# A change to a kernel

A Trainium2 kernel in raw Bass. Each change is traced through the code before it is run; then its result is given, and at the end why.

## The inputs

From the reference program:

~~~python
D_MODEL = 1024
BATCH = 1
SEQ = 512
DEPTH = 2
EPS = 1e-6
GRID_W = 64
POOL_WINDOWS = (2, 4, 8, 16)
N_POOL_GROUPS = 4
POOL_GROUP_DIM = D_MODEL // 8
POOL_DIM = N_POOL_GROUPS * POOL_GROUP_DIM
ATT_HEADS = 8
ATT_KV_HEADS = 2
ATT_HEAD_DIM = D_MODEL // 16
ATT_Q_DIM = ATT_HEADS * ATT_HEAD_DIM
ATT_KV_DIM = ATT_KV_HEADS * ATT_HEAD_DIM
Q_BLOCK = 128
ROPE_THETA = 10000.0
EVEN_IN_DIM = POOL_DIM + ATT_Q_DIM + 2 * ATT_KV_DIM
EVEN_MIX_DIM = POOL_DIM + ATT_Q_DIM
MLSTM_HEADS = 8
MLSTM_QK_DIM = D_MODEL // 16
MLSTM_V_DIM = D_MODEL // 8
MLSTM_QK_WIDTH = MLSTM_HEADS * MLSTM_QK_DIM
MLSTM_V_WIDTH = MLSTM_HEADS * MLSTM_V_DIM
N_GATES = 4 * MLSTM_HEADS
ODD_IN_DIM = 2 * MLSTM_QK_WIDTH + 2 * MLSTM_V_WIDTH + N_GATES
CONV_K = 5
CHUNK = 128
FFN_HIDDEN = -(-8 * D_MODEL // (3 * 256)) * 256
DEPTH_2 = 1
CHUNK_2 = 64
N_MEM = 256
MEM_HEADS = 4
MEM_HEAD_DIM = D_MODEL // MEM_HEADS
MIX_WIDTH = D_MODEL
HG_WIDTH = MIX_WIDTH // 2
HG_HEADS = 4
SB_HEADS = 8
SB_BLOCK = 128
def setup_inputs(seed=0):
    out = dict(first_inputs(seed))
    for name, value in second_inputs(seed + 1).items():
        if name != "x":
            out[name + "_2"] = value
    return out
def setup_inputs(seed=0):
    import zlib
    import numpy as np
    out = dict(_drawn_inputs(seed))
    spreads = {}
    factors = {'ev_b_pool': 4.911,
     'ev_q_gain': 8.0,
     'ev_k_gain': 8.0,
     'od_conv_b': 8.0,
     'ffn1_norm_2': 8.0,
     'mix_norm_2': 4.08,
     'hg_gnorm_2': 8.0,
     'sb_gnorm_2': 45.242,
     'mem_q_norm_2': 8.0,
     'mem_kv_norm_2': 8.0,
     'ffn2_norm_2': 25.141}
    for name, (base, spread) in spreads.items():
        noise = np.random.default_rng([zlib.crc32(name.encode()), seed]).standard_normal(out[name].shape)
        drawn = base * np.exp(spread * noise) if base else spread * noise
        out[name] = __import__('jax').numpy.asarray(drawn.astype(out[name].dtype))
    for name, factor in factors.items():
        out[name] = (out[name] * factor).astype(out[name].dtype)
    return out
~~~

## The kernel

This version passes the check below. Parts that the changes do not touch are left out, as marked.

~~~python
from contextlib import ExitStack, contextmanager
import numpy as np
import concourse.bass as bass
from concourse import mybir
ALU = mybir.AluOpType
ACT = mybir.ActivationFunctionType
AX = mybir.AxisListType
F32 = mybir.dt.float32
F32R = mybir.dt.float32r
I32 = mybir.dt.int32
P = 128
D = 1024
S = 512
KC = D // P
TB = S // P
FF = 2816
FB = FF // P
N_MEM = 256
# ... lines 19 to 22 left out
ADA_UNITS = 2 * 3 * KC
# ... lines 24 to 54 left out
LEVELS = 7
MIX_TABLES = (LEVELS + 1) * P + S
class Steps:
    def __init__(self, eng, sem):
        self.eng, self.sem, self.n, self.loop = eng, sem, 0, 0
    def add(self, ins):
        ins.then_inc(self.sem, 1)
        self.n += 1
    def settle(self):
        self.eng.wait_ge(self.sem, self.loop + self.n)
    def link(self, ins):
        self.add(ins)
        self.settle()
def program(nc, xT, memT, stream, params, tables, even_tables, mix_tables, w_pool, outT):
    ctx = ExitStack()
    with ctx:
# ... lines 71 to 77 left out
        h_hi = place("h_hi", [P, KC, S], F32R)
        h_lo = place("h_lo", [P, KC, S], F32R)
# ... lines 80 to 87 left out
        small = place("small", [P, 512])
# ... lines 89 to 92 left out
        def area(start, *shape):
            n = int(np.prod(shape))
            assert start + n <= WORK, (start, shape)
            v = work[:, start:start + n]
            if len(shape) == 2:
                v = v.rearrange("p (a b) -> p a b", a=shape[0])
            if len(shape) == 3:
                v = v.rearrange("p (a b c) -> p a b c", a=shape[0], b=shape[1])
            return v
# ... lines 102 to 105 left out
        bank = ctx.enter_context(nc.psum_tensor("bank", [P, 8, 512], F32))
# ... lines 107 to 111 left out
        ident, ones = table("ident"), table("ones")
        eps = col("eps")
        sems = {}
        def sem(name):
            assert name not in sems, name
            sems[name] = ctx.enter_context(nc.semaphore(name))
            return sems[name]
        setup_loaded = sem("setup_loaded")
        even_loaded = sem("even_loaded")
        mix_loaded = sem("mix_loaded")
        mem_loaded = sem("mem_loaded")
# ... lines 123 to 125 left out
        lo_split = sem("lo_split")
        unit_used = sem("unit_used")
        x_ready = sem("x_ready")
        stored = sem("stored")
        def slot(m):
            return m % 2
        def split_hi(act, m, i=0):
            act.wait_ge(landed[slot(m)], 16 * ((ADA_UNITS + m) // 2 + 1) + 16 * i)
            if m >= 2:
                act.wait_ge(unit_used, m - 1 + 2 * i)
            nc.scalar.activation(w_hi[:, slot(m), :], raw[:, slot(m), :], ACT.Copy).then_inc(hi_split, 1)
        def split_lo(dve, m, i=0):
            dve.wait_ge(hi_split, m + 1 + 2 * i)
            nc.vector.tensor_tensor(w_lo[:, slot(m), :], raw[:, slot(m), :], w_hi[:, slot(m), :],
                                    ALU.subtract).then_inc(lo_split, 1)
        def split_next_hi(act, m, i=0):
            if m + 2 < n_units:
                split_hi(act, m + 2, i)
        def split_next_lo(dve, m, i=0):
            if m + 2 < n_units:
                split_lo(dve, m + 2, i)
        def three_passes(out, stationary, moving, first, last):
            nc.tensor.matmul(out, stationary[0], moving[0], start=first, stop=False)
            nc.tensor.matmul(out, stationary[0], moving[1], start=False, stop=False)
            return nc.tensor.matmul(out, stationary[1], moving[0], start=False, stop=last)
        def unit_cols(m):
            return [w[:, slot(m), :].rearrange("p (k n) -> p k n", k=KC) for w in (w_hi, w_lo)]
        def features(pe, m, block, out, wait_chunk=None, src=None, i=0):
            hh, hl = src or (h_hi, h_lo)
            wh, wl = unit_cols(m)
            c0 = block * P
            for k in range(KC):
                if wait_chunk:
                    wait_chunk(pe, k)
# ... lines 160 to 165 stand in the diff
            for t in range(blocks):
                r = slice(t * P, t * P + P)
                for k in range(KC):
                    last = three_passes(out[:, t, :], (hh[:, k, r], hl[:, k, r]),
                                        (wh[:, k, c0:c0 + n], wl[:, k, c0:c0 + n]), k == 0, k == KC - 1)
            return last
        def two_banks(m, blocks=TB, n=256):
            b = 2 * slot(m)
            return bank[:, b:b + 2, :].rearrange("p a n -> p (a n)")[:, 0:blocks * n].rearrange(
                "p (t n) -> p t n", t=blocks)
        class Conditioning:
# ... lines 177 to 185 left out
            def vector(self, dve, st):
                dve.wait_ge(setup_loaded, 48)
                dve.wait_ge(self.silu_done, 1)
                def pair_of_thirds(i, first):
                    for r in range(2):
                        for k in range(KC):
# ... lines 192 to 198 left out
                            else:
                                dve.wait_ge(ada_used, n + 2 * KC * i)
                                ins = nc.vector.scalar_tensor_tensor(self.acc[:, r, :], raw[:, n % 2, :],
# ... lines 202 to 214 left out
            def tensor(self, pe):
                pe.wait_ge(setup_loaded, 48)
                for q in range(6):
                    pe.wait_ge(ada_used, KC * (q + 1))
                    for b in range(16):
                        last = nc.tensor.matmul(bank[:, 0, 16 * q + b:16 * q + b + 1],
                                                self.acc[:, q % 2, b * P:b * P + P], ones[:, 0:1],
                                                start=True, stop=True)
                    last.then_inc(self.summed, 1)
# ... lines 224 to 252 stand in the diff
                for k in range(KC):
# ... lines 254 to 288 stand in the diff
                    dve.wait_ge(unit_used, m + 1)
                    for b in range(2):
# ... lines 291 to 306 stand in the diff
        gated = sem("gated")
        g_hi_done = sem("g_hi_done")
        g_ready = sem("g_ready")
        down_block = sem("down_block")
        class FeedForward:
            silu, gu = area(2 * FB * S, 2, S), area(2 * FB * S + 2 * S, 2, S)
            def __init__(self, name, gate, norm):
                self.m0, self.gate, self.norm = FIRST_UNIT[name], gate, norm
                self.md = self.m0 + FB
                self.j0 = FB * ffns[0]
                self.f = ffns[0]
# ... lines 318 to 323 stand in the diff
                    act.wait_ge(unit_used, m + 1 + 2 * i)
                    nc.scalar.activation(self.silu[:, r, :], bank[:, b, :], ACT.Silu).then_inc(silu_done, 1)
                    act.wait_ge(gated, self.j0 + r + 1 + 2 * i)
                    nc.scalar.activation(g_hi[:, bass.ds(2 * i + r, 1), :], self.gu[:, r:r + 1, :],
                                         ACT.Copy).then_inc(g_hi_done, 1)
                    split_next_hi(act, m, i)
                with act.Fori(0, FB // 2) as i:
                    block(0, i)
                    block(1, i)
                def rows(d, i):
                    act.wait_ge(unit_used, self.md + d + 1 + 2 * i)
                    split_next_hi(act, self.md + d, i)
                rows(0, 0)
                with act.Fori(0, 4) as i:
# ... lines 338 to 344 stand in the diff
                    dve.wait_ge(silu_done, self.j0 + r + 1 + 2 * i)
                    nc.vector.tensor_tensor(self.gu[:, r, :], self.silu[:, r, :], bank[:, b + 1, :],
                                            ALU.mult).then_inc(gated, 1)
                    dve.wait_ge(g_hi_done, self.j0 + r + 1 + 2 * i)
                    nc.vector.tensor_tensor(g_lo[:, bass.ds(2 * i + r, 1), :], self.gu[:, r:r + 1, :],
                                            g_hi[:, bass.ds(2 * i + r, 1), :], ALU.subtract).then_inc(g_ready, 1)
                    split_next_lo(dve, m, i)
                with dve.Fori(0, FB // 2) as i:
                    block(0, i)
                    block(1, i)
                split_next_lo(dve, self.md)
# ... lines 356 to 361 stand in the diff
                    else:
# ... lines 363 to 379 stand in the diff
                with pe.Fori(1, FB // 2) as i:
                    block(0, i)
                    block(1, i)
                def rows(d, i, first=False, end=False):
                    m = self.md + d
# ... lines 385 to 393 stand in the diff
                                            (g_hi[:, c, :], g_lo[:, c, :]), first and k == 0, end and k == 1)
# ... lines 395 to 402 stand in the diff
                rows(9, 0)
                rows(10, 0, end=True)
        tails = [0]
        tail_cols = 0
        class ToFeatures:
            def __init__(self, name, rows, first, n, group=None, squares=None, gate=None, gain=None, banks=(4, 5),
                         ready=None):
                self.rows, self.first, self.n, self.group, self.squares = rows, first, n, group, squares
                self.gate, self.gain, self.banks, self.ready = gate, gain, banks, ready
                self.count = TB * n * P // group if group else 0
                self.sq = sem(name + "_sq")
                self.ss = sem(name + "_ss")
                self.root = sem(name + "_root")
                self.rows_ready = sem(name + "_rows_ready")
                self.turned = sem(name + "_turned")
                self.hi = sem(name + "_hi")
                self.lo = sem(name + "_lo")
                self.sums, self.roots, self.inv = (small[:, a:a + self.count] for a in (0, 64, 128))
# ... lines 421 to 424 left out
            def scalar_norm(self, act):
                if self.group:
                    self.ready(act)
                    nc.scalar.activation(self.squares, self.flat(self.rows), ACT.Square).then_inc(self.sq, 1)
                    act.wait_ge(self.ss, 1)
                    nc.scalar.activation(self.roots, self.sums, ACT.Sqrt, bias=eps,
                                         scale=1.0 / self.group).then_inc(self.root, 1)
            def vector_norm(self, dve, st):
                if self.group:
                    dve.wait_ge(self.sq, 1)
                    nc.vector.tensor_reduce(self.sums, self.squares.rearrange("p (a g) -> p a g", g=self.group),
                                            AX.X, ALU.add).then_inc(self.ss, 1)
                    dve.wait_ge(self.root, 1)
# ... lines 438 to 456 left out
            def vector(self, dve, st):
                self.vector_norm(dve, st)
                for b in range(self.n):
# ... lines 460 to 462 left out
                    if self.gain:
                        ins = nc.vector.scalar_tensor_tensor(out, src, self.gain(b), hi, ALU.mult, ALU.subtract)
                    else:
                        ins = nc.vector.tensor_tensor(out, src, hi, ALU.subtract)
# ... lines 467 to 479 left out
            def wait_chunk(self, eng, k):
                if self.first <= k < self.first + self.n:
                    eng.wait_ge(self.lo, k - self.first + 1)
        class Softmax:
            def __init__(self, name, n, keys, scale, scores, values, out, n_out, p, pt, ready):
                self.n, self.keys, self.scale, self.scores, self.values, self.out = n, keys, scale, scores, values, out
                self.n_out, self.p, self.pt, self.ready = n_out, p, pt, ready
                (self.scored, self.max_done, self.p_done, self.turned, self.pt_done, self.summed,
                 self.out_done) = (sem(name + s) for s in ("_scored", "_max_done", "_p_done", "_turned", "_pt_done",
                                                           "_summed", "_out_done"))
                self.mx, self.nm, self.rs, self.rc = (small[:, 192 + 32 * a:224 + 32 * a] for a in range(4))
# ... lines 491 to 550 left out
        class Even:
# ... lines 552 to 559 left out
            sq = area(11264, 5, S)
            qn = area(13824, 5, S)
            counts, cos, sin, wp = (area(16384, 4, S), area(18432, S), area(18944, S), area(19456, 4, P))
            inv, t = area(19968, S), area(20480, 2, S)
            p, pt = area(21504, 2, S), area(22528, 2, S)
            out = area(23552, TB, 4 * P)
            def __init__(self, norm):
# ... lines 567 to 574 left out
                def scores(s):
                    head, t = s // TB, s % TB
                    b, half = head // 2, slice(64 * (head % 2), 64 * (head % 2) + 64)
                    return [(self.qk[half, b, t * P:t * P + P], self.qk[half, 4, :])]
                def values(s, k):
                    half = 64 * ((s // TB) % 2)
# ... lines 581 to 588 left out
            def wait_chunk(self, eng, k):
                if k < 4:
                    eng.wait_ge(self.mix_lo, k + 1)
                else:
                    self.tail.wait_chunk(eng, k)
            def scalar(self, act, st):
# ... lines 595 to 612 left out
                nc.scalar.activation(self.sq.rearrange("p a n -> p (a n)"), self.qk.rearrange("p a n -> p (a n)"),
                                     ACT.Square).then_inc(self.sq_done, 1)
                act.wait_ge(self.ms_mm, 1)
                nc.scalar.activation(self.t[0:16, 0, :], bank[0:16, 4, :], ACT.Sqrt, bias=par[0:16, PCOL["eps"]:PCOL["eps"] + 1],
                                     scale=1.0 / 64).then_inc(self.rooted, 1)
                for g in range(4):
                    act.wait_ge(self.pool_out, g + 1)
                    nc.scalar.activation(h_hi[:, g, :], self.mixed[:, g, :], ACT.Copy).then_inc(self.mix_hi, 1)
                self.softmax.scalar(act, st)
                self.tail.scalar(act, st)
            def vector(self, dve, st):
                for u in range(5):
                    if u == 1:
                        dve.wait_ge(unit_used, self.m0 + 1)
# ... lines 627 to 647 left out
                nc.vector.reciprocal(self.inv[0:16, :], self.t[0:16, 0, :]).then_inc(self.inv_done, 1)
# ... lines 649 to 675 left out
            def tensor(self, pe):
                for u in range(5):
                    m, b = self.m0 + u, 2 * slot(self.m0 + u)
                    pe.wait_ge(lo_split, m + 1)
                    if u >= 2:
# ... lines 681 to 690 stand in the diff
                pair = table("pair_rows")
                for b in range(5):
                    last = nc.tensor.matmul(bank[0:16, 4, :], pair[:, 15 - 2 * b:31 - 2 * b], self.sq[:, b, :],
                                            start=(b == 0), stop=(b == 4))
# ... lines 695 to 700 left out
                pe.wait_ge(self.inv_done, 1)
                def spread(b):
                    if b >= 2:
                        pe.wait_ge(self.normed, b - 1)
                    rows = table("pair_spread")[0:16, b * P:b * P + P]
# ... lines 706 to 719 left out
        class Mlstm:
            R, H, PAD = 40, 8, 4
# ... lines 722 to 730 left out
            md = area(21568, 2, S)
            m = area(22592, S)
            acc = area(23104, 2, S)
            def __init__(self, norm):
                self.norm, self.m0 = norm, FIRST_UNIT["odd_in"]
                (self.s_evac, self.s_sel, self.s_abs, self.s_ln, self.s_em, self.s_em_in, self.s_cols_mm, self.s_cols,
                 self.s_conv, self.s_silu, self.s_scored, self.s_spread, self.s_masked, self.s_weights, self.s_se,
                 self.s_summed, self.s_out) = (
                    sem("mlstm_" + n) for n in ("evac", "sel", "abs", "ln", "em", "em_in", "cols_mm", "cols", "conv",
                                                "silu", "scored", "spread", "masked", "weights", "se", "summed",
                                                "out"))
                self.tail = ToFeatures("mlstm_rows", self.out, 0, 8, group=P, squares=self.squares, gate=self.o,
                                       gain=lambda b: col("head_gain", b), banks=(0, 1),
                                       ready=lambda act: act.wait_ge(self.s_out, 2 * self.H))
                self.gcol, self.emcol = small[:, 320:480], small[:, 160:320]
            def span(self, d, a):
                return (a * P, S) if d == 0 else (0, (a + 1) * P)
            def wait_chunk(self, eng, k):
                self.tail.wait_chunk(eng, k)
            def scalar(self, act, st):
                R = self.R
                for u in range(13):
# ... lines 753 to 772 left out
                    if u == 2:
                        act.wait_ge(self.s_abs, 1)
                        st.link(nc.scalar.activation(self.ex[0:R, :], self.ab[0:R, :], ACT.Exp, scale=-1.0))
                        nc.scalar.activation(self.ln[0:R, :], self.ex[0:R, :], ACT.Ln, bias=1.0).then_inc(self.s_ln, 1)
# ... lines 777 to 779 left out
                    if u == 7:
                        for c in range(8):
                            act.wait_ge(self.s_conv, c + 1)
                            nc.scalar.activation(self.qk[:, c, :], self.acc_of(c), ACT.Silu,
                                                 bias=col("conv_b", c)).then_inc(self.s_silu, 1)
                act.wait_ge(self.s_cols, 1)
                for q in range(2 * self.H):
# ... lines 787 to 791 left out
                    for a in range(TB):
                        lo, hi = self.span(d, a)
                        seg = self.e[:, q % 2, self.SEG[d][a]:self.SEG[d][a] + hi - lo]
                        bias = self.gcol[:, a * R + r:a * R + r + 1]
                        at_ = a * P - lo
                        ins = nc.scalar.activation(seg[:, at_:at_ + P], self.md[:, q % 2, a * P:a * P + P], ACT.Exp,
                                                   bias=bias, scale=-1.0)
                        if hi - lo > P:
                            st.add(ins)
                            rest = (P, hi - lo) if d == 0 else (0, hi - lo - P)
                            ins = nc.scalar.activation(seg[:, rest[0]:rest[1]],
                                                       bank[:, 4 + q % 2, lo + rest[0]:lo + rest[1]], ACT.Exp,
                                                       bias=bias, scale=-1.0)
# ... lines 805 to 811 left out
            def vector(self, dve, st):
                R = self.R
                rows = (slice(0, 8), slice(32, 40))
                for u in range(13):
# ... lines 816 to 850 left out
                    if 1 <= u < 5:
                        dve.wait_ge(self.s_evac, u + 1)
                        for c in (2 * u - 2, 2 * u - 1):
                            acc = self.acc_of(c)
                            for j in range(5):
# ... lines 856 to 859 left out
                                else:
                                    ins = nc.vector.scalar_tensor_tensor(acc, src, w, acc, ALU.mult, ALU.add)
# ... lines 862 to 984 left out
        class Hgrn:
# ... lines 986 to 996 left out
            def __init__(self, norm):
                self.norm, self.m0 = norm, FIRST_UNIT["mix_in"]
                (self.s_evac, self.s_f, self.s_lf, self.s_b, self.s_diff, self.s_e, self.s_kq, self.s_mm, self.s_cp,
                 self.s_summed, self.s_out, self.s_lb) = (
                    sem("hgrn_" + n) for n in ("evac", "f", "lf", "b", "diff", "e", "kq", "mm", "cp", "summed", "out",
                                               "lb"))
                self.tail = ToFeatures("hgrn_rows", self.out, 0, 4, group=P, squares=self.squares, gate=self.gate,
                                       gain=lambda b: col("hg_gnorm", b), banks=(0, 1),
                                       ready=lambda act: act.wait_ge(self.s_out, self.H))
                self.lb, self.one_lb = small[:, 192:196], small[:, 196:200]
                self.lbt = small[:, 200:224]
                self.tot01 = small[:, 224:228]
            def scalar(self, act, st):
# ... lines 1010 to 1030 left out
                for h in range(self.H):
                    bh = self.b[:, h, :]
                    for l in range(self.STEPS):
# ... lines 1034 to 1051 left out
                        for t, (sign, bias) in enumerate(parts):
                            ins = nc.scalar.activation(e[:, t * P:t * P + P], bh[:, t * P:t * P + P], ACT.Exp,
                                                       bias=bias, scale=sign)
# ... lines 1055 to 1066 left out
            def vector(self, dve, st):
# ... lines 1068 to 1078 left out
                dve.wait_ge(mix_loaded, 16)
# ... lines 1080 to 1132 left out
            def keep(self, dve, g):
# ... lines 1134 to 1144 left out
                if l < LEVELS:
                    dve.wait_ge(self.s_cp, h * (self.STEPS + 1) + l + 1)
                    nc.vector.copy_predicated(near, self.masks[:, l:l + 1, :].bitcast(I32).to_broadcast([P, TB, P]),
                                              src.rearrange("p (a t) -> p a t", a=TB)).then_inc(self.s_cp, 1)
                elif l == LEVELS:
                    nc.vector.tensor_copy(far[:, 0:256], src[:, 0:256]).then_inc(self.s_cp, 1)
                else:
                    nc.vector.tensor_copy(far[:, 256:768], src).then_inc(self.s_cp, 1)
            def tensor(self, pe):
                for u in range(14):
                    m, b = self.m0 + u, 2 * slot(self.m0 + u)
# ... lines 1156 to 1163 stand in the diff
                    last.then_inc(unit_used, 1)
                pe.wait_ge(self.s_evac, 14)
                for g in range(self.H * self.STEPS):
                    h, l = g // self.STEPS, g % self.STEPS
# ... lines 1168 to 1209 left out
        class Stick:
# ... lines 1211 to 1218 left out
            def __init__(self, hgrn):
                self.hg = hgrn
                (self.s_z, self.s_abs, self.s_ln, self.s_l, self.s_suf, self.s_x, self.s_nx, self.s_a, self.s_o,
                 self.s_out) = (sem("stick_" + n) for n in ("z", "abs", "ln", "l", "suf", "x", "nx", "a", "o", "out"))
                self.squares = area(6144 + 2048, 2048)
                self.tail = ToFeatures("stick_rows", self.out, 4, 4, group=64, squares=self.squares,
                                       gain=lambda b: col("sb_gnorm", b), banks=(0, 1),
                                       ready=lambda act: act.wait_ge(self.s_out, self.H))
# ... lines 1227 to 1230 left out
            def wait_chunk(self, eng, k):
                self.hg.tail.wait_chunk(eng, k)
                self.tail.wait_chunk(eng, k)
            def tensor(self, pe):
                pe.wait_ge(self.hg.tail.lo, 4)
                for i in range(self.H + 2):
                    h = i
                    if h < self.H:
                        half = slice(64 * (h % 2), 64 * (h % 2) + 64)
# ... lines 1240 to 1271 left out
            def vector(self, dve, st):
                for i in range(self.H + 1):
# ... lines 1274 to 1284 left out
                    if h >= 0:
# ... lines 1286 to 1292 left out
                        for a in range(TB):
                            ins = nc.vector.tensor_tensor(z[:, self.diag(a)], z[:, self.diag(a)], table("neg_strict"),
# ... lines 1295 to 1300 left out
                    if h < self.H:
# ... lines 1302 to 1304 left out
                        for a in range(TB):
                            ins = nc.vector.tensor_tensor(l[:, self.diag(a)], l[:, self.diag(a)], table("strict"),
# ... lines 1307 to 1312 left out
            def scalar(self, act, st):
                for i in range(self.H + 2):
                    h = i
                    if h < self.H:
# ... lines 1317 to 1319 left out
                        nc.scalar.activation(e, e, ACT.Ln, bias=1.0).then_inc(self.s_ln, 1)
# ... lines 1321 to 1326 left out
                        act.wait_ge(self.s_o, h + 1)
                        nc.scalar.activation(self.out[:, :, h * 64:h * 64 + 64],
                                             bank[:, 6 + h % 2, 0:256].rearrange("p (t n) -> p t n", t=TB),
                                             ACT.Copy).then_inc(self.s_out, 1)
# ... lines 1331 to 1336 stand in the diff
            def scalar(self, act, st):
                self.hg.scalar(act, st)
                self.hg.tail.scalar(act, st)
                self.sb.scalar(act, st)
# ... lines 1341 to 1347 left out
        class Memory:
            HEADS = 4
            mt, sq, t = area(8192, KC, N_MEM), area(10240, KC, N_MEM), area(12288, KC, N_MEM)
# ... lines 1351 to 1354 left out
            root, rstd = area(23552, N_MEM), area(23808, N_MEM)
            def __init__(self, norm):
                self.norm, self.m0 = norm, FIRST_UNIT["mem_kv"]
                (self.s_sq, self.s_ms, self.s_root, self.s_scaled, self.s_hi, self.s_lo, self.s_evac) = (
                    sem("mem_" + n) for n in ("sq", "ms", "root", "scaled", "hi", "lo", "evac"))
                def scores(s):
                    h, t = s // TB, s % TB
                    return [(self.q[:, 2 * h + c, t * P:t * P + P], self.kt[:, 2 * h + c, :]) for c in range(2)]
                def values(s, k):
                    h = s // TB
                    return self.v[:, k, 256 * h:256 * h + 256]
                def out(s):
                    h, t = s // TB, s % TB
                    return self.out[:, t, 256 * h:256 * h + 256]
                self.softmax = Softmax("mem", self.HEADS * TB, N_MEM, 256 ** -0.5, scores, values, out, 256, self.p,
                                       self.pt, lambda pe: pe.wait_ge(self.s_evac, 12))
                self.tail = ToFeatures("mem_rows", self.out, 0, KC,
                                       ready=lambda pe: pe.wait_ge(self.softmax.out_done, self.HEADS * TB))
                self.wait_chunk = self.tail.wait_chunk
            def scalar(self, act, st):
                act.wait_ge(mem_loaded, 16)
                nc.scalar.activation(self.sq.rearrange("p a n -> p (a n)"), self.mt.rearrange("p a n -> p (a n)"),
                                     ACT.Square).then_inc(self.s_sq, 1)
                act.wait_ge(self.s_ms, 1)
                nc.scalar.activation(self.root, bank[:, 5, 0:N_MEM], ACT.Sqrt, bias=eps, scale=1.0 / D).then_inc(
# ... lines 1380 to 1397 left out
            def vector(self, dve, st):
                dve.wait_ge(mem_loaded, 16)
# ... lines 1400 to 1412 left out
            def tensor(self, pe):
# ... lines 1414 to 1419 left out
                for u in range(12):
                    m, b = self.m0 + u, 2 * slot(self.m0 + u)
                    pe.wait_ge(lo_split, m + 1)
                    if u >= 2:
                        pe.wait_ge(self.s_evac, u - 1)
                    if u < 4:
                        features(pe, m, 0, bank[:, b, 0:N_MEM], src=(mem_hi, mem_lo))
# ... lines 1427 to 1434 stand in the diff
                self.tail.tensor(pe)
        def shift_of(layer, part):
            return lambda k: mod[:, 48 * layer + 8 * part + k:48 * layer + 8 * part + k + 1]
        def scale_of(layer, part):
            return lambda k: mod1[:, 48 * layer + 8 * part + k:48 * layer + 8 * part + k + 1]
        def gain_of(name):
            return lambda k: col(name, k)
        def constant(name):
            return lambda k: col(name)
        DOWN, OUT = 0, 4
        stages = [Conditioning()]
        def add(stage):
            stages.append(stage)
# ... lines 1448 to 1475 stand in the diff
            for dst, src in ((par, params), (tab, tables)):
                sp.dma_start(dst[:, :], src[:, :]).then_inc(setup_loaded, 16)
            sp.dma_start(x[:, :, :], xT[:, :, :]).then_inc(setup_loaded, 16)
            def load(n, at_unit, r):
                sp.dma_start(raw[:, r, :], stream[at_unit, :, :].rearrange("o p n -> p (o n)")).then_inc(landed[r], 16)
            for n in range(2):
                load(n, slice(n, n + 1), n)
            with sp.Fori(1, ADA_UNITS // 2) as i:
                for r in range(2):
                    sp.wait_ge(ada_used, 2 * i + r - 1)
                    load(r, bass.ds(2 * i + r, 1), r)
            for m in range(2):
                sp.wait_ge(ada_used, ADA_UNITS - 1 + m)
                load(m, slice(ADA_UNITS + m, ADA_UNITS + m + 1), m)
            with sp.Fori(1, n_units // 2) as i:
# ... lines 1491 to 1496 stand in the diff
            sp.wait_ge(stored, 16 * KC)
        @block.gpsimd
        def _(pool):
# ... lines 1500 to 1509 stand in the diff
            for stage in stages:
                stage.scalar(act, st)
        @block.vector
        def _(dve):
            st = Steps(dve, sem("dve_steps"))
            for stage in stages:
                stage.vector(dve, st)
# ... lines 1517 to 1530 left out
def build_stream(i):
# ... lines 1532 to 1534 left out
    even = np.concatenate([w[:, 0:512], heads, w[:, 1024:]], axis=1)
    wo = i["ev_w_out"][0]
    even_out = np.concatenate([wo[0:512], wo[512:].reshape(2, 4, 64, D).transpose(1, 0, 2, 3).reshape(512, D)], axis=0)
    w = i["od_w_in"][0]
    gates = np.concatenate([w[:, 3072:], np.zeros((D, 224), w.dtype)], axis=1)
    odd = np.concatenate([gates, w[:, 0:3072]], axis=1)
    w = i["w_in_2"][0]
    q, f, rest = w[:, 0:512], w[:, 512:1024], w[:, 1024:]
    mix = np.concatenate([f, q, rest], axis=1)
# ... lines 1544 to 1571 left out
def build_tables():
# ... lines 1573 to 1592 left out
    even = np.concatenate([np.tile(np.concatenate(counts)[None, :], (P, 1)), np.cos(ang), sign * np.sin(ang)], axis=1)
# ... lines 1594 to 1599 left out
    mix = np.concatenate([np.asarray(m, f) for m in masks] + [run.astype(f)], axis=1)
    return tables, np.ascontiguousarray(even.astype(f)), np.ascontiguousarray(mix)
def kernel(**inputs):
# ... lines 1603 to 1605 left out
    tables, even_tables, mix_tables = build_tables()
# ... lines 1607 to 1623 left out
~~~

## The check

Each version is built for the chip and then run in the instruction-level simulator with its race detector on. The run must end, and the outputs must be finite and agree with the reference within bounds. A version can fail by a data race, a semaphore race, a deadlock, NaN or inf, wrong values, a read of memory that it has not written, or a refusal by the build. The simulator fills memory that was never written with NaN and refuses most reads of bytes that still belong to an earlier tile.

## Change 1, to the kernel above

~~~diff
--- before.py
+++ after.py
@@ -160,6 +160,15 @@
                 last = three_passes(out, (wh[:, k, c0:c0 + P], wl[:, k, c0:c0 + P]), (hh[:, k, :], hl[:, k, :]),
                                     k == 0, k == KC - 1)
             return last
+        def both_features(pe, m, out, wait_chunk):
+            wh, wl = unit_cols(m)
+            for k in range(KC):
+                wait_chunk(pe, k)
+                for b in range(2):
+                    r = slice(b * P, b * P + P)
+                    last = three_passes(out[:, b, :], (wh[:, k, r], wl[:, k, r]), (h_hi[:, k, :], h_lo[:, k, :]),
+                                        k == 0, k == KC - 1)
+            return last
         def tokens(pe, m, out, blocks=TB, c0=0, n=256, src=None):
             hh, hl = src or (h_hi, h_lo)
             wh, wl = unit_cols(m)
@@ -224,29 +233,46 @@
         norms = [0]
         updates = [0]
         sq_done = sem("sq_done")
+        sq_added = sem("sq_added")
         ms_done = sem("ms_done")
         root_done = sem("root_done")
+        inv_done = sem("inv_done")
+        row_done = sem("row_done")
         scaled = sem("scaled")
         h_hi_done = sem("h_hi_done")
         h_ready = sem("h_ready")
         class Norm:
-            def __init__(self, scale, shift, free_bank, final=False, root_at=24576):
+            ROW = 6
+            root, inv = small[:, 480:480 + TB], small[:, 484:484 + TB]
+            def __init__(self, scale, shift, free_bank, before=None, final=False):
                 self.n, self.scale, self.shift, self.bank, self.final = norms[0], scale, shift, free_bank, final
                 self.version = updates[0]
+                self.late = before.last_unit if before else None
+                if before:
+                    before.after = self
                 norms[0] += 1
                 self.sq, self.t = area(0, KC, S), area(4096, KC, S)
-                self.root, self.rstd = area(root_at, S), area(root_at + S, S)
             def wait_x(self, eng, k):
                 if self.version:
                     eng.wait_ge(x_ready, KC * (self.version - 1) + k + 1)
             def wait_chunk(self, eng, k):
                 eng.wait_ge(h_ready, KC * self.n + k + 1)
+            def square(self, act, k):
+                self.wait_x(act, k)
+                nc.scalar.activation(self.sq[:, k, :], x[:, k, :], ACT.Square).then_inc(sq_done, 1)
+            def gpsimd(self, pool):
+                for k in range(1, KC - 1):
+                    pool.wait_ge(sq_done, KC * self.n + k + 1)
+                    if k > 1:
+                        pool.wait_ge(sq_added, (KC - 2) * self.n + k - 1)
+                    nc.gpsimd.tensor_tensor(self.sq[:, 0, :], self.sq[:, 0, :], self.sq[:, k, :],
+                                            ALU.add).then_inc(sq_added, 1)
             def scalar(self, act, st):
-                for k in range(KC):
-                    self.wait_x(act, k)
-                    nc.scalar.activation(self.sq[:, k, :], x[:, k, :], ACT.Square).then_inc(sq_done, 1)
+                if self.late is None:
+                    for k in range(KC):
+                        self.square(act, k)
                 act.wait_ge(ms_done, self.n + 1)
-                nc.scalar.activation(self.root[:, :], bank[:, self.bank, :], ACT.Sqrt, bias=eps,
+                nc.scalar.activation(self.root, bank[:, self.bank, 0:TB], ACT.Sqrt, bias=eps,
                                      scale=1.0 / D).then_inc(root_done, 1)
                 if self.final:
                     return
@@ -254,35 +280,51 @@
                     act.wait_ge(scaled, KC * self.n + k + 1)
                     nc.scalar.activation(h_hi[:, k, :], self.t[:, k, :], ACT.Identity,
                                          bias=self.shift(k)).then_inc(h_hi_done, 1)
+                    if k == 2 and self.late is not None:
+                        split_next_hi(act, self.late)
             def vector(self, dve, st):
-                self.wait_x(dve, KC - 1)
                 dve.wait_ge(root_done, self.n + 1)
-                st.link(nc.vector.reciprocal(self.rstd[:, :], self.root[:, :]))
+                nc.vector.reciprocal(self.inv, self.root).then_inc(inv_done, 1)
                 def low(k):
                     dve.wait_ge(h_hi_done, KC * self.n + k + 1)
                     nc.vector.scalar_tensor_tensor(h_lo[:, k, :], self.t[:, k, :], self.shift(k), h_hi[:, k, :],
                                                    ALU.add, ALU.subtract).then_inc(h_ready, 1)
+                self.wait_x(dve, KC - 1)
+                dve.wait_ge(row_done, self.n + 1)
                 for k in range(KC):
-                    nc.vector.scalar_tensor_tensor(self.t[:, k, :], x[:, k, :], self.scale(k), self.rstd[:, :],
+                    nc.vector.scalar_tensor_tensor(self.t[:, k, :], x[:, k, :], self.scale(k), bank[:, self.ROW, :],
                                                    ALU.mult, ALU.mult).then_inc(scaled, 1)
                     if k and not self.final:
                         low(k - 1)
                 if not self.final:
                     low(KC - 1)
+                    if self.late is not None:
+                        split_next_lo(dve, self.late)
             def tensor(self, pe):
-                for k in range(KC):
-                    pe.wait_ge(sq_done, KC * self.n + k + 1)
-                    last = nc.tensor.matmul(bank[:, self.bank, :], ones[:, :], self.sq[:, k, :],
-                                            start=(k == 0), stop=(k == KC - 1))
+                pe.wait_ge(sq_added, (KC - 2) * (self.n + 1))
+                pe.wait_ge(sq_done, KC * (self.n + 1))
+                for t in range(TB):
+                    for k in (0, KC - 1):
+                        last = nc.tensor.matmul(bank[:, self.bank, t:t + 1], self.sq[:, k, t * P:t * P + P],
+                                                ones[:, 0:1], start=(k == 0), stop=(k > 0))
                 last.then_inc(ms_done, 1)
+                pe.wait_ge(inv_done, self.n + 1)
+                for t in range(TB):
+                    last = nc.tensor.matmul(bank[:, self.ROW, t * P:t * P + P],
+                                            self.inv[:, t:t + 1].to_broadcast([P, P]), ident, start=True, stop=True)
+                last.then_inc(row_done, 1)
         class Project:
             def __init__(self, name, gate, wait_chunk):
                 self.m0, self.gate, self.wait_chunk = FIRST_UNIT[name], gate, wait_chunk
                 self.base = KC * updates[0]
                 updates[0] += 1
+                self.last_unit, self.after = self.m0 + 3, None
             def scalar(self, act, st):
                 for u in range(4):
-                    split_next_hi(act, self.m0 + u)
+                    if u < 3:
+                        split_next_hi(act, self.m0 + u)
+                    for b in range(2):
+                        self.after.square(act, 2 * u + b)
             def vector(self, dve, st):
                 for u in range(4):
                     m = self.m0 + u
@@ -291,16 +333,19 @@
                         o = 2 * u + b
                         nc.vector.scalar_tensor_tensor(x[:, o, :], bank[:, 2 * slot(m) + b, :], self.gate(o),
                                                        x[:, o, :], ALU.mult, ALU.add).then_inc(x_ready, 1)
-                    split_next_lo(dve, m)
+                    if u < 3:
+                        split_next_lo(dve, m)
             def tensor(self, pe):
                 for u in range(4):
                     m = self.m0 + u
                     pe.wait_ge(lo_split, m + 1)
                     if u >= 2:
                         pe.wait_ge(x_ready, self.base + 2 * (u - 1))
-                    for b in range(2):
-                        last = features(pe, m, b, bank[:, 2 * slot(m) + b, :],
-                                        self.wait_chunk if u == 0 and b == 0 else None)
+                    if u == 0:
+                        last = both_features(pe, m, bank[:, 2 * slot(m):2 * slot(m) + 2, :], self.wait_chunk)
+                    else:
+                        for b in range(2):
+                            last = features(pe, m, b, bank[:, 2 * slot(m) + b, :])
                     last.then_inc(unit_used, 1)
         ffns = [0]
         silu_done = sem("silu_done")
@@ -318,6 +363,7 @@
                 ffns[0] += 1
                 self.base = KC * updates[0]
                 updates[0] += 1
+                self.last_unit, self.after = self.md + 10, None
             def scalar(self, act, st):
                 def block(r, i):
                     m, b = self.m0 + r, 2 * slot(self.m0 + r)
@@ -338,7 +384,8 @@
                     rows(1, i)
                     rows(2, i)
                 rows(9, 0)
-                rows(10, 0)
+                for k in range(KC):
+                    self.after.square(act, k)
             def vector(self, dve, st):
                 def block(r, i):
                     m, b = self.m0 + r, 2 * slot(self.m0 + r)
@@ -356,6 +403,7 @@
                 with dve.Fori(0, 4) as i:
                     split_next_lo(dve, self.md + 1, i)
                     split_next_lo(dve, self.md + 2, i)
+                split_next_lo(dve, self.md + 9)
                 for o in range(KC):
                     if o < KC - 1:
                         dve.wait_ge(down_block, (KC - 1) * self.f + o + 1)
@@ -363,17 +411,17 @@
                         dve.wait_ge(unit_used, self.md + 11)
                     nc.vector.scalar_tensor_tensor(x[:, o, :], bank[:, o, :], self.gate(o), x[:, o, :],
                                                    ALU.mult, ALU.add).then_inc(x_ready, 1)
-                split_next_lo(dve, self.md + 9)
-                split_next_lo(dve, self.md + 10)
             def tensor(self, pe):
                 def block(r, i, first=False):
                     m = self.m0 + r
                     pe.wait_ge(lo_split, m + 1 + 2 * i)
                     if not first:
                         pe.wait_ge(gated, self.j0 + r - 1 + 2 * i)
-                    for b in range(2):
-                        last = features(pe, m, b, bank[:, 2 * slot(m) + b, :],
-                                        self.norm.wait_chunk if first and r == 0 and b == 0 else None)
+                    if first and r == 0:
+                        last = both_features(pe, m, bank[:, 2 * slot(m):2 * slot(m) + 2, :], self.norm.wait_chunk)
+                    else:
+                        for b in range(2):
+                            last = features(pe, m, b, bank[:, 2 * slot(m) + b, :])
                     last.then_inc(unit_used, 1)
                 block(0, 0, True)
                 block(1, 0, True)
@@ -385,9 +433,17 @@
                     wh, wl = (w[:, slot(m), :].rearrange("p (k n) -> p k n", k=2) for w in (w_hi, w_lo))
                     pe.wait_ge(lo_split, m + 1 + 2 * i)
                     order = [(k, o) for k in range(2) for o in range(KC)]
+                    early, late = 2 * slot(self.md), 2 * slot(self.md + 1)
+                    if first:
+                        banks = (4, 5, 6, 7, early, early + 1, late, late + 1)
+                        order = [(k, o) for k in range(2) for o in banks]
                     if end:
                         order = [(k, o) for o in range(KC) for k in range(2)]
                     for k, o in order:
+                        if first and k == 0 and o == early:
+                            pe.wait_ge(gated, self.j0 + FB - 1)
+                        if first and k == 0 and o == late:
+                            pe.wait_ge(gated, self.j0 + FB)
                         c = bass.ds(2 * d + k + 4 * i, 1)
                         r = slice(o * P, o * P + P)
                         last = three_passes(bank[:, o, :], (wh[:, k, r], wl[:, k, r]),
@@ -395,8 +451,9 @@
                         if end and k == 1 and o < KC - 1:
                             last.then_inc(down_block, 1)
                     last.then_inc(unit_used, 1)
+                pe.wait_ge(g_ready, self.j0 + 2)
+                rows(0, 0, first=True)
                 pe.wait_ge(g_ready, self.j0 + FB)
-                rows(0, 0, first=True)
                 with pe.Fori(0, 4) as i:
                     rows(1, i)
                     rows(2, i)
@@ -681,10 +738,13 @@
                         pe.wait_ge(self.evac, 2 * (u - 1))
                     elif u == 0:
                         pe.wait_ge(Conditioning.mod_done, 1)
-                    features(pe, m, 0, bank[:, b, :], self.norm.wait_chunk if u == 0 else None)
-                    if u < 4:
+                    if u == 0:
+                        last = both_features(pe, m, bank[:, b:b + 2, :], self.norm.wait_chunk)
+                    else:
+                        features(pe, m, 0, bank[:, b, :])
+                    if 0 < u < 4:
                         last = features(pe, m, 1, bank[:, b + 1, :])
-                    else:
+                    elif u == 4:
                         last = tokens(pe, m, bank[:, b + 1, :].rearrange("p (t n) -> p t n", t=TB), c0=P, n=P)
                     last.then_inc(unit_used, 1)
                 pe.wait_ge(self.sq_done, 1)
@@ -1156,8 +1216,10 @@
                     pe.wait_ge(lo_split, m + 1)
                     if u >= 2:
                         pe.wait_ge(self.s_evac, u - 1)
-                    if u // 2 in (0, 1, 4, 5):
-                        features(pe, m, 0, bank[:, b, :], self.norm.wait_chunk if u == 0 else None)
+                    if u == 0:
+                        last = both_features(pe, m, bank[:, b:b + 2, :], self.norm.wait_chunk)
+                    elif u // 2 in (0, 1, 4, 5):
+                        features(pe, m, 0, bank[:, b, :])
                         last = features(pe, m, 1, bank[:, b + 1, :])
                     else:
                         last = tokens(pe, m, two_banks(m))
@@ -1331,6 +1393,7 @@
                 self.tail.scalar(act, st)
         class Mix:
             def __init__(self, norm):
+                self.norm = norm
                 self.hg = Hgrn(norm)
                 self.sb = Stick(self.hg)
                 self.wait_chunk = self.sb.wait_chunk
@@ -1427,8 +1490,10 @@
                         last = features(pe, m, 1, bank[:, b + 1, 0:N_MEM], src=(mem_hi, mem_lo))
                     elif u < 8:
                         last = tokens(pe, m, two_banks(m, MB), blocks=MB, src=(mem_hi, mem_lo))
+                    elif u == 8:
+                        last = both_features(pe, m, bank[:, b:b + 2, :], self.norm.wait_chunk)
                     else:
-                        features(pe, m, 0, bank[:, b, :], self.norm.wait_chunk if u == 8 else None)
+                        features(pe, m, 0, bank[:, b, :])
                         last = features(pe, m, 1, bank[:, b + 1, :])
                     last.then_inc(unit_used, 1)
                 self.softmax.tensor(pe)
@@ -1448,28 +1513,28 @@
             return stage
         norm = add(Norm(scale_of(0, 1), shift_of(0, 0), OUT))
         even = add(Even(norm))
-        add(Project("even_out", shift_of(0, 2), even.wait_chunk))
-        norm = add(Norm(scale_of(0, 4), shift_of(0, 3), OUT))
-        add(FeedForward("ffn0", shift_of(0, 5), norm))
-        norm = add(Norm(scale_of(1, 1), shift_of(1, 0), DOWN))
+        last = add(Project("even_out", shift_of(0, 2), even.wait_chunk))
+        norm = add(Norm(scale_of(0, 4), shift_of(0, 3), OUT, last))
+        last = add(FeedForward("ffn0", shift_of(0, 5), norm))
+        norm = add(Norm(scale_of(1, 1), shift_of(1, 0), DOWN, last))
         odd = add(Mlstm(norm))
-        add(Project("odd_out", shift_of(1, 2), odd.wait_chunk))
-        norm = add(Norm(scale_of(1, 4), shift_of(1, 3), OUT))
-        add(FeedForward("ffn1", shift_of(1, 5), norm))
-        norm = add(Norm(gain_of("ffn1_norm"), constant("zero"), DOWN))
-        add(FeedForward("ffn2", constant("half"), norm))
+        last = add(Project("odd_out", shift_of(1, 2), odd.wait_chunk))
+        norm = add(Norm(scale_of(1, 4), shift_of(1, 3), OUT, last))
+        last = add(FeedForward("ffn1", shift_of(1, 5), norm))
+        norm = add(Norm(gain_of("ffn1_norm"), constant("zero"), DOWN, last))
+        last = add(FeedForward("ffn2", constant("half"), norm))
         mix_tables_free = KC * updates[0]
-        norm = add(Norm(gain_of("mix_norm"), constant("zero"), DOWN, root_at=22528))
+        norm = add(Norm(gain_of("mix_norm"), constant("zero"), DOWN, last))
         mix = add(Mix(norm))
-        add(Project("mix_out", constant("one"), mix.wait_chunk))
+        last = add(Project("mix_out", constant("one"), mix.wait_chunk))
         mem_free = KC * updates[0]
-        norm = add(Norm(gain_of("mem_q_norm"), constant("zero"), OUT))
+        norm = add(Norm(gain_of("mem_q_norm"), constant("zero"), OUT, last))
         memory = add(Memory(norm))
-        add(Project("mem_out", constant("one"), memory.wait_chunk))
-        norm = add(Norm(gain_of("ffn2_norm"), constant("zero"), OUT))
-        add(FeedForward("ffn3", constant("half"), norm))
+        last = add(Project("mem_out", constant("one"), memory.wait_chunk))
+        norm = add(Norm(gain_of("ffn2_norm"), constant("zero"), OUT, last))
+        last = add(FeedForward("ffn3", constant("half"), norm))
+        final = add(Norm(gain_of("final_norm"), constant("zero"), DOWN, last, final=True))
         n_units = N_UNITS
-        final = add(Norm(gain_of("final_norm"), constant("zero"), DOWN, final=True))
         block = ctx.enter_context(nc.Block())
         @block.sync
         def _(sp):
@@ -1491,6 +1556,9 @@
                 for r in range(2):
                     sp.wait_ge(lo_split, 2 * i + r - 1)
                     load(r, bass.ds(2 * i + (ADA_UNITS + r), 1), r)
+            if n_units % 2:
+                sp.wait_ge(lo_split, n_units - 2)
+                load(0, slice(ADA_UNITS + n_units - 1, ADA_UNITS + n_units), 0)
             for k in range(KC):
                 sp.wait_ge(scaled, KC * final.n + k + 1)
                 sp.dma_start(outT[:, k, :], final.t[:, k, :]).then_inc(stored, 16)
@@ -1500,10 +1568,15 @@
             pool.dma_start(area(16384, 4 * S), even_tables[:, 0:4 * S]).then_inc(even_loaded, 16)
             pool.dma_start(area(18432, 2 * S), even_tables[:, 4 * S:6 * S]).then_inc(even_loaded, 16)
             pool.dma_start(area(19456, 4 * P), w_pool[:, :]).then_inc(even_loaded, 16)
-            pool.wait_ge(x_ready, mix_tables_free)
-            pool.dma_start(area(24064, MIX_TABLES), mix_tables[:, :]).then_inc(mix_loaded, 16)
-            pool.wait_ge(x_ready, mem_free)
-            pool.dma_start(area(8192, KC * N_MEM), memT[:, :]).then_inc(mem_loaded, 16)
+            for stage in stages:
+                if stage.__class__ is Norm:
+                    stage.gpsimd(pool)
+                if stage is mix.norm:
+                    pool.wait_ge(x_ready, mix_tables_free)
+                    pool.dma_start(area(24064, MIX_TABLES), mix_tables[:, :]).then_inc(mix_loaded, 16)
+                if stage is memory.norm:
+                    pool.wait_ge(x_ready, mem_free)
+                    pool.dma_start(area(8192, KC * N_MEM), memT[:, :]).then_inc(mem_loaded, 16)
         @block.scalar
         def _(act):
             st = Steps(act, sem("act_steps"))
~~~

### Trace

1. Hunks in order.
 - `both_features`: eight chunks, two banks per chunk, two open groups.
 - `Norm`: semaphores `sq_added`, `inv_done`, `row_done`; `root`/`inv` in `small[:, 480:488]`; Pool sums; token-major mean square in `bank[:, self.bank, 0:4]`; row spread into bank 6; one split moved inside.
 - `Project`: squares interleaved, last split dropped, `both_features` for unit 0.
 - `FeedForward`: squares at the end, `split_next_lo(dve, self.md + 9)` moved up, md+10 dropped, first `rows` starts at `g_ready` j0+2 in a new bank order.
 - Even, Hgrn: `both_features` for the first unit; Memory: `both_features` for unit 8.
 - `Mix.norm`; stage list with `before`; `root_at` gone.
 - Sync: odd-unit load. Pool: loop over stages, the two late DMAs inside it.

2. `both_features` writes `out[:, b, :]`, each b a bank of its own. For k=0 both get start; k=1..7 accumulate; k=7 stops. The Trainium skill's PSUM page says a start clears bits over one bank and the written quadrants, so bank b's start leaves bank b+1 alone. Weight columns are b*128..b*128+127, as in `features`. Closed.

3. Squares, n=0: `late` is None, so ACT squares k=0..7. Pool k=1 waits `sq_done` 2 (rows 0 and 1 written); k=2 waits `sq_done` 3 and `sq_added` 1; k=6 waits 7 and 5. Six increments, KC-2. PE waits `sq_added` 6 and `sq_done` 8, then uses rows 0 and 7. Row 0 holds squares 0..6, row 7 the last. For n=1 the thresholds are 10.. and 6+.., total 12 and 16. Each semaphore has one incrementing engine. Operands are fp32 SBUF, legal for GpSimd, and the Pool read-after-write is waited, as that engine requires.

4. Mean square: `lhsT` = `sq[:, k, t*P:t*P+P]`, `rhs` = `ones[:, 0:1]`, so output partition m, column t is token 128t+m. Does the start of column t+1 spoil column t? It clears bits, not data, and column t's two matmuls have finished. The ACT root reads four columns after `ms_done`; DVE's reciprocal waits `root_done`; PE waits `inv_done`.

5. Spread: out[m, j] = sum over p of inv[p, t]·ident[p, j] = inv[j, t], the same on every m, at columns 128t+j. That is the old row layout of `rstd`. Four starts in bank 6 cover disjoint, complete groups. DVE waits `row_done` and reads x from SBUF and one PSUM tensor, within the single PSUM input allowed. A stationary of step 0 is an ordinary free-dimension pattern, and the partition dimension still steps one row.

6. Does `small[:, 480:488]` collide? Printed users: ToFeatures up to 160, Softmax 192..320, Mlstm `emcol` 160..320 and `gcol` 320..480, Hgrn up to 228. The width is 512. `inv` of norm n+1 is written after DVE passed `row_done` n+1 of norm n, so PE's old read is over.

7. Bank 6 against neighbours. DVE reads it until its last `scaled`. Even, Hgrn and FeedForward put unit 0 in banks 0..3 and wait for h chunks. Memory's first units do not read its norm's h: u<8 goes to `2 * slot(m)` pairs 0..3, and its printed root read is bank 5. Its softmax follows units 8..11, whose `both_features` waits `h_ready`, behind all eight spread reads. Stick's readers of banks 6 and 7 end before its tail's `lo`, which Project's PE waits for. For norms with bank 0 (DOWN), PE starts after eight squares, each behind `x_ready`, hence after DVE's reads of all eight banks.

8. Early squares in Project: u=0 issues split m0+2, then squares 0 and 1, waiting `x_ready` base+1 and base+2. DVE's two updates need only unit m0. DVE then waits `hi_split` m0+3, which ACT issued before the squares. Units m0+2 and m0+3 follow; u=3 squares 6 and 7. No cycle. Overwriting words 0..4095: the first `x_ready` follows unit m0, whose PE waited on all eight chunks, so the earlier stage's data there have been consumed.

9. Early squares in FeedForward cover the same words. If `g_hi` starts at word 0 (its placement is left out), they hold blocks 0..7, while the last `rows(10)` reads c=20 and 21. `x_ready` 1 follows `down_block` 1 inside `rows(10)`. Matmuls complete in order per the TensorE page of the Trainium skill, so rows 0..9 are done. Closed.

10. Moved split: `late` = m0+3 or md+10. ACT after h_hi k=2 splits late+2, needing `unit_used` late+1 (met) and `landed`; the load waits `lo_split` late+1, met since unit late ran. DVE's low split follows low(7). The next stage's first unit late+1 was split at late-1 (`rows(9, 0)` and the moved md+9 line, or u=2), and its own first split is late+3. Order of `hi_split` counts is kept. For the final norm ACT returns early, but late+2 is past `n_units`, so both halves are skipped.

11. First `rows`: PE has issued block 21; `lo_split` md+1 comes from block 20's split. `g_ready` j0+2 covers c=0 and 1. Banks 4..7 carry no block output. md = m0+22 has slot(m0), so `early` is block 20's pair; `gated` j0+21 is block 20's multiply, which had waited `silu_done`, so ACT's read of the pair is over too. `late` waits j0+22 for block 21. k=0 gives a start on each of eight banks, k=1 adds. `g_ready` j0+22 precedes `rows(1)`. Does DVE's block 21 need anything from `rows(0)`? It needs `unit_used` md, set by block 21, so no cycle.

12. Unit count: 5+4+33+13+4+33+33+14+4+12+4+33 = 192, even, so the odd load is not emitted.

13. Pool order: mix tables at 24064..25599 go after mix.norm's sums and `x_ready`, after the last gu use (23552..24575), and the old root and rstd are gone. memT at 8192 follows its norm's sums, words 0..4095; that norm's t is 4096..8191. Neither norm waits for those loads. `Mix.norm` and `Memory.norm` both exist.

14. Even: u=0 sets `last`, 0<u<4 the second feature, u=4 tokens. PE still waits `mod_done` before bank 0.

15. No fault found. The riskiest new access is PE's early `rows(0)` writing block pairs still being read; `pe.wait_ge(gated, self.j0 + FB - 1)` and `pe.wait_ge(gated, self.j0 + FB)` close it. Residual risk: the placement of `g_hi` and the full list of users of `small` are left out. The forecast is a pass.

Verdict before the run: it passes the check (chance of passing: 87 in 100).

### Result

The version passed the check.

## Why change 1 passed

A near version failed with a data race:

~~~text
PsumBankConflict: PSUM bank conflict (core 0): Activation READ(bank) and the earlier PE WRITE(bank) both use PSUM bank 0, partitions 0-31, and nothing orders them: the earlier instruction is PE instruction #2018 and engine Activation is only synchronized with PE instructions through #2003.
Prior Instruction I-5938 :  PE Matmult out=[dt.float32@bank_set:[[4096, 128], [1, 512]]] in=[dt.float32r@g_hi_62_set:[[11264, 128], [1, 512]], dt.float32r@w_lo_54_set+2048:[[4096, 128], [1, 128]]] start_tensor_calc=False stop_tensor_calc=False tile_size=(128, 128) tile_position=(0, 0) 
[cut]
~~~

From that version to this one:

~~~diff
--- before.py
+++ after.py
@@ -434,12 +434,14 @@
                     pe.wait_ge(lo_split, m + 1 + 2 * i)
                     order = [(k, o) for k in range(2) for o in range(KC)]
+                    early, late = 2 * slot(self.md), 2 * slot(self.md + 1)
                     if first:
-                        order = [(k, o) for k in range(2) for o in (4, 5, 6, 7, 0, 1, 2, 3)]
+                        banks = (4, 5, 6, 7, early, early + 1, late, late + 1)
+                        order = [(k, o) for k in range(2) for o in banks]
                     if end:
                         order = [(k, o) for o in range(KC) for k in range(2)]
                     for k, o in order:
-                        if first and k == 0 and o == 0:
+                        if first and k == 0 and o == early:
                             pe.wait_ge(gated, self.j0 + FB - 1)
-                        if first and k == 0 and o == 2:
+                        if first and k == 0 and o == late:
                             pe.wait_ge(gated, self.j0 + FB)
                         c = bass.ds(2 * d + k + 4 * i, 1)
~~~

The likeliest break is the early `rows(0, 0, first=True)`. It now starts at `pe.wait_ge(g_ready, self.j0 + 2)`, while the last two blocks' outputs may still be unread in PSUM. `gated` j0+21 frees block 20's pair and j0+22 frees block 21's, because each multiply waited for `silu_done`. The gates must therefore sit on the right pairs.

`early, late = 2 * slot(self.md), 2 * slot(self.md + 1)` does that. Since md = m0+22, block 20 shares md's slot, whatever the parity of m0.

The near version fixed the order at 0, 1, 2, 3 and waited j0+21 before bank 0. The message's PE write goes to bank 0 and reads `w_lo` at +2048, which is slot 1, so md is odd. Block 20 then held banks 2 and 3, and block 21 held banks 0 and 1. Bank 0 was written after block 20's gate only.

The Activation read is likely block 21's Silu read of `bank[:, b, :]`; the message does not print that instruction. With md even, the fixed order would coincide with the new one (not run on its own).

The deciding rule, in the message and in the Trainium skill's PSUM page, is that two engines must be ordered on a bank and quadrant. The pass says nothing about the chip.

The trace in hindsight. Step 11 decided it: "md = m0+22 has slot(m0), so `early` is block 20's pair". It ties each gate to its pair without assuming a parity, which is where the near version broke.

The count of 192 in step 12 recomputes.

Step 9 rested on an unprinted placement of `g_hi`, and step 6 on an incomplete list of users of `small`. The passing run settles both for the simulator. Step 7 names no bank for Mlstm's first units, whose lines are left out; the pass covers that too.

To carry over. When matmuls start early into PSUM banks that alternate by unit parity, derive both the bank order and the waits from the same slot function, and test them with an odd and an even first unit.
